# A change to a kernel

A Trainium2 kernel in Tile. Each change is traced through the code before it is run; then its result is given, and at the end why.

## The inputs

From the reference program:

~~~python
D_MODEL = 1024
BATCH = 1
SEQ = 512
DEPTH = 2
GRID_W = 64
CTX_LEN = 256
HEAD_DIM = 64
CONV_W = 512
CONV_K = 31
NA_HEADS = 8
NA_W = NA_HEADS * HEAD_DIM
NA_KH_MAX = 8
NA_KW = 16
NA_QCW = 16
NA_KCW = 32
NA_NCB = GRID_W // NA_QCW
GQA_Q_HEADS = 8
GQA_KV_HEADS = 2
GQA_Q_W = GQA_Q_HEADS * HEAD_DIM
GQA_KV_W = GQA_KV_HEADS * HEAD_DIM
Q_BLOCK = 128
N_BRANCH = 3
FFN_HIDDEN = ((8 * D_MODEL + 767) // 768) * 256
ROPE_THETA = 10000.0
EPS = 1e-6
NEG = -1e30
IN_SPLITS = (2 * CONV_W, NA_W, NA_W, NA_W, GQA_Q_W, GQA_KV_W, GQA_KV_W, N_BRANCH * D_MODEL)
IN_WIDTH = sum(IN_SPLITS)
kernel_name = "hybrid_conv_natten_gqa_diffusion_trunk"
_drawn_inputs = setup_inputs
def setup_inputs(seed: int = 0) -> dict:
    key = jax.random.key(seed)
    ks = jax.random.split(key, 23)
    L, D = DEPTH, D_MODEL
    def nrm(k, shape, s):
        return jax.random.normal(k, shape, jnp.float32) * s
    return {
        "x": nrm(ks[0], (BATCH, SEQ, D), 1.0),
        "c": nrm(ks[1], (BATCH, D), 1.0),
        "ctx": nrm(ks[2], (BATCH, CTX_LEN, D), 1.0),
        "c_ctx": nrm(ks[3], (D,), 1.0),
        "w_mod": nrm(ks[4], (L, D, 6 * D), 0.5 * D ** -0.5),
        "b_mod": nrm(ks[5], (L, 6 * D), 0.01),
        "norm1_g": 1.0 + nrm(ks[6], (L, D), 0.05),
        "norm2_g": 1.0 + nrm(ks[7], (L, D), 0.05),
        "w_in": nrm(ks[8], (L, D, IN_WIDTH), D ** -0.5),
        "conv_w": nrm(ks[9], (L, CONV_K, CONV_W), CONV_K ** -0.5),
        "conv_b": nrm(ks[10], (L, CONV_W), 0.01),
        "conv_ln_g": 1.0 + nrm(ks[11], (L, CONV_W), 0.05),
        "conv_ln_b": nrm(ks[12], (L, CONV_W), 0.01),
        "w_conv_out": nrm(ks[13], (L, CONV_W, D), CONV_W ** -0.5),
        "na_rpb": nrm(ks[14], (L, NA_HEADS, 2 * NA_KH_MAX - 1, 2 * NA_KW - 1), 0.1),
        "w_na_out": nrm(ks[15], (L, NA_W, D), NA_W ** -0.5),
        "q_norm_g": 1.0 + nrm(ks[16], (L, HEAD_DIM), 0.05),
        "k_norm_g": 1.0 + nrm(ks[17], (L, HEAD_DIM), 0.05),
        "w_gqa_out": nrm(ks[18], (L, GQA_Q_W, D), GQA_Q_W ** -0.5),
        "w_out": nrm(ks[19], (L, D, D), D ** -0.5),
        "w_ffn_in": nrm(ks[20], (L, D, 2 * FFN_HIDDEN), D ** -0.5),
        "w_ffn_out": nrm(ks[21], (L, FFN_HIDDEN, D), FFN_HIDDEN ** -0.5),
        "final_g": 1.0 + nrm(ks[22], (D,), 0.05),
    }
def setup_inputs(seed=0):
    import zlib
    import numpy as np
    out = dict(_drawn_inputs(seed))
    spreads = {}
    factors = {'b_mod': 4.298,
     'norm1_g': 6.256,
     'conv_b': 8.0,
     'conv_ln_g': 6.424,
     'conv_ln_b': 8.0,
     'na_rpb': 8.0,
     'q_norm_g': 8.0,
     'k_norm_g': 8.0}
    for name, (base, spread) in spreads.items():
        noise = np.random.default_rng([zlib.crc32(name.encode()), seed]).standard_normal(out[name].shape)
        drawn = base * np.exp(spread * noise) if base else spread * noise
        out[name] = __import__('jax').numpy.asarray(drawn.astype(out[name].dtype))
    for name, factor in factors.items():
        out[name] = (out[name] * factor).astype(out[name].dtype)
    return out
~~~

## The kernel

This version passes the check below. Parts that the changes do not touch are left out, as marked.

~~~python
from contextlib import ExitStack
import concourse.bass as bass
import concourse.tile as tile
from concourse import mybir
from concourse._compat import with_exitstack
from concourse.masks import make_identity
F32 = mybir.dt.float32
F32R = mybir.dt.float32r
AF = mybir.ActivationFunctionType
ALU = mybir.AluOpType
AX = mybir.AxisListType
PSUM = bass.MemoryType.PSUM
DRAM = bass.MemoryType.DRAM
PE = mybir.EngineType.PE
SP = mybir.EngineType.SP
P = 128
DEPTH = 2
D = 1024
KT = D // P
SEQ = 512
CTX = 256
TOK = SEQ + CTX
EPS = 1e-6
NEG = -1e30
NPRE = 3
SKEW = 3
NHID = 22
# ... lines 28 to 34 stand in the diff
NVEC = V_FINAL + 8
def f32(ap):
    return ap.bitcast(F32)
@with_exitstack
def trunk(es: ExitStack, tc: tile.TileContext, xin, cvec, vecs, gq, rope, wmod_s, wmod_r, w_in, w_gqa,
          rpb, w_br, w_out, w_fi, w_fo, out):
    nc = tc.nc
    act, dve, pool, pe, dma = nc.scalar, nc.vector, nc.gpsimd, nc.tensor, nc.sync
    cp = es.enter_context(tc.tile_pool(name="const", bufs=1))
    mp = es.enter_context(tc.tile_pool(name="main", bufs=1))
    dp = es.enter_context(tc.tile_pool(name="spill", bufs=1, space=DRAM))
    pp = es.enter_context(tc.tile_pool(name="psum", bufs=1, space=PSUM))
    NU = TUNE["nu"]
    def unit(name, dt=F32):
        return mp.tile([P, TOK], dt, tag="u", bufs=NU, name=name)
    def wide(name, dt=F32):
        return mp.tile([P, 816], dt, tag="U", bufs=6, name=name)
    def small(name, n):
        return mp.tile([P, n], F32, tag="sm%d" % n, bufs=8, name=name)
    PS_BUFS = dict(zip(("mm", "s", "t", "o"), TUNE["ps"]))
    def psum(tag, name):
        return pp.tile([P, 512], F32, tag=tag, bufs=PS_BUFS[tag], name=name)
    turn = [0]
    def psum_any(name):
        turn[0] += 1
        return psum(("mm", "s", "mm", "s", "s")[turn[0] % 5], name)
# ... lines 61 to 66 left out
    cT = cp.tile([P, KT, 2], F32, name="cT")
    dma.dma_start(cT, cvec)
    vec = cp.tile([P, NVEC], F32, name="vec")
    dma.dma_start(vec, vecs)
    cs = cp.tile([P, KT, 2], F32, name="cs")
    cth = cp.tile([P, KT, 2], F32, name="cth")
    act.activation(cth, cT, AF.Tanh, scale=0.5)
    dve.tensor_scalar(cth, cth, 0.5, 0.5, ALU.mult, ALU.add)
    dve.tensor_mul(cs, cth, cT)
    cs4 = cp.tile([P, KT, 4], F32R, name="cs4")
    dve.tensor_copy(cs4[:, :, 0:2], cs)
    dve.tensor_sub(cs4[:, :, 2:4], cs, f32(cs4[:, :, 0:2]))
    cs0 = cp.tile([P, KT, 4], F32, name="cs0")
# ... lines 80 to 83 left out
    mods = [cp.tile([P, 48, 2], F32, name="mods%d" % l) for l in range(DEPTH)]
    scl1 = [cp.tile([P, KT, 2], F32, name="scl1_%d" % l) for l in range(DEPTH)]
    scl2 = [cp.tile([P, KT, 2], F32, name="scl2_%d" % l) for l in range(DEPTH)]
    hlb = cp.tile([P, DEPTH * 4], F32, name="hlb")
    for l in range(DEPTH):
        dve.tensor_scalar(hlb[:, l * 4:l * 4 + 4], vec[:, l * V_LAYER + V_LB:l * V_LAYER + V_LB + 4],
                          0.5, None, ALU.mult)
    xd = dp.tile([KT, P, TOK], F32, name="xd")
    gd = [dp.tile([24, P, TOK], F32, name="gd%d" % l) for l in range(DEPTH)]
    od = [dp.tile([8, P, TOK], F32, name="od%d" % l) for l in range(DEPTH)]
# ... lines 94 to 97 left out
    def load_w(src, n):
        raw = mp.tile([P, 1024], F32, tag="wraw", bufs=TUNE["rb"], name="wraw")
        dma.dma_start(raw[:, :n], src)
        hi = mp.tile([P, 1024], F32R, tag="whi", bufs=TUNE["wb"], name="whi")
        lo = mp.tile([P, 1024], F32R, tag="wlo", bufs=TUNE["wb"], name="wlo")
        act.copy(hi[:, :n], raw[:, :n])
        last_lo[0] = dve.tensor_sub(lo[:, :n], raw[:, :n], f32(hi[:, :n])).ins
        return hi, lo
    def load_wk(src, k):
        hi, lo = load_w(src, k * P)
        return (hi[:, :k * P].rearrange("p (k f) -> p k f", k=k),
                lo[:, :k * P].rearrange("p (k f) -> p k f", k=k))
    def group_steps(ps, wk, ah, al, c0, c1):
        n = len(ah)
        i = 0
        for k in range(n):
            for w, a in ((wk[0], ah), (wk[0], al), (wk[1], ah)):
                pe.matmul(ps[:, :c1 - c0], w[:, k, :], a[k][:, c0:c1], start=i == 0, stop=i == 3 * n - 1)
                i += 1
            yield 3 * (c1 - c0)
    def drain(steps):
        for _ in steps:
            pass
    def group(*args):
        drain(group_steps(*args))
    def mods_start(sp, blk):
        st = {}
        def load(kk):
            raw = sp.tile([P, 1024], F32, tag="sraw", bufs=6, name="sraw")
            dma.dma_start(raw, wmod_s[blk, kk])
            st[kk] = [(cs0, raw)]
            if kk % 2 == 1:
                hi = sp.tile([P, 1024], F32R, tag="shi", bufs=3, name="shi")
                lo = sp.tile([P, 1024], F32R, tag="slo", bufs=3, name="slo")
                act.copy(hi, raw)
                dve.tensor_sub(lo, raw, f32(hi))
                st[kk] = [(cs4, hi), (cs4, lo)]
        def mul(kk):
            if kk == 0:
                st["ps"] = psum("mm", "mps")
            for i in range(2):
                k = kk * 2 + i
                for j, (c, w) in enumerate(st[kk]):
                    pe.matmul(st["ps"][0:4, :], c[:, k, :], w[:, i * 512:i * 512 + 512],
                              start=k + j == 0, stop=k == KT - 1 and j == 1)
        def fin():
            row = sp.tile([4, 512], F32, tag="srow", bufs=2, name="srow")
            act.copy(row, st["ps"][0:4, :])
            po = psum("t", "mpo")
# ... lines 147 to 157 left out
    def mods_rest(rp, l, blk, nv=2, on_pool=False):
        st = {}
        def piece(k):
            raw = rp.tile([P, 512], F32, tag="mraw", bufs=2, name="mraw")
            dma.dma_start(raw, wmod_r[l, blk, k])
            if k == 0:
                st["a"] = mp.tile([P, 2, 512], F32, tag="macc", bufs=1, name="macc")
            a = st["a"]
            for v in range(nv):
                c = cs[:, k, v:v + 1]
                if on_pool:
                    if k == 0:
                        pool.tensor_scalar(a[:, v, :], raw, c, 1.0, ALU.mult, ALU.mult)
                    else:
                        t = rp.tile([P, 512], F32, tag="mtmp", bufs=1, name="mtmp")
                        pool.tensor_scalar(t, raw, c, 1.0, ALU.mult, ALU.mult)
                        pool.tensor_add(a[:, v, :], a[:, v, :], t)
                elif k == 0:
                    dve.tensor_scalar(a[:, v, :], raw, c, None, ALU.mult)
                else:
                    dve.scalar_tensor_tensor(a[:, v, :], raw, c, a[:, v, :], ALU.mult, ALU.add)
        def fin():
            ps = psum("t", "mps")
            a = st["a"]
# ... lines 182 to 186 left out
            dve.tensor_tensor(mods[l][:, f0:f0 + 4, 0:nv],
                              ps[:, 0:8].rearrange("p (i v) -> p i v", v=2)[:, :, 0:nv],
                              lv(l, V_BM + f0, 4).unsqueeze(2).broadcast_to([P, 4, nv]), ALU.add)
        return [lambda k=k: piece(k) for k in range(KT)] + [None, None, fin]
    def make_scale(dst, l, goff, m0, nv=2):
        for v in range(nv):
            dve.scalar_tensor_tensor(dst[:, :, v], mods[l][:, m0:m0 + 8, v], 1.0, lv(l, goff, 8),
                                     ALU.add, ALU.mult)
    def col_power(acc, offs, scale, name):
        n = len(offs)
        ps = psum("t", "ss")
        for j, o in enumerate(offs):
            pe.matmul(ps[:, j:j + 1], acc[:, o:o + P], ones[:, 0:1], start=True, stop=True)
        return power(ps, n, scale, name)
    def power(ps, n, scale, name):
        v = small(name + "v", 24)
        dve.tensor_scalar(v[:, :n], ps[:, :n], scale, EPS, ALU.mult, ALU.add)
# ... lines 204 to 206 left out
    def bcast_diag(r, n):
        dg = unit("dg")
        dve.tensor_tensor(dg[:, :n * P].rearrange("p (n t) -> p n t", t=P),
                          ident.unsqueeze(1).broadcast_to([P, n, P]),
                          r[:, :n].unsqueeze(2).broadcast_to([P, n, P]), ALU.mult)
        return dg
    def bcast_mm(dg, n, tag, name):
        res = []
        for c0 in range(0, n * P, 512):
            c1 = min(c0 + 512, n * P)
            ps = psum(tag, name)
            pe.matmul(ps[:, :c1 - c0], ones, dg[:, c0:c1], start=True, stop=True)
            res.append((ps, c0, c1))
        return res
    def bcast_cols(r, n, tag, name):
        return bcast_mm(bcast_diag(r, n), n, tag, name)
    def square_acc(xt, acc, f, c0, c1):
        if f == 0:
            act.activation(acc[:, c0:c1], xt[:, c0:c1], AF.Square)
        else:
# ... lines 227 to 261 stand in the diff
          tc.manual_schedule(engines={PE, SP, mybir.EngineType.DVE, mybir.EngineType.Activation,
                                      mybir.EngineType.Pool})):
        acc = unit("acc")
        xts = []
        blks = [mods_start(sp, blk) for blk in (0, 2, 1, 3)]
        def load_x(f):
            xt = unit("x0")
            dma.dma_start(xt, xin[f])
            square_acc(xt, acc, f, 0, TOK)
            xts.append(xt)
        rb = unit("rb")
        st = {}
        def r_part(i):
            if i == 0:
                st["r"] = col_power(acc, [j * P for j in range(TOK // P)], 1.0 / D, "n")
            elif i == 1:
                st["dg"] = bcast_diag(st["r"], TOK // P)
            else:
                for ps, c0, c1 in bcast_mm(st["dg"], TOK // P, "s", "nbc"):
                    act.copy(rb[:, c0:c1], ps[:, :c1 - c0])
        xr = {}
        H = [], []
        def xr_part(k, eng):
            xr[k] = unit("xr")
            eng.tensor_mul(xr[k], xts[k], rb)
        def norm_part(k):
            h, lo = unit("hh", F32R), unit("hl", F32R)
            t = xr[k]
            for c0, c1, v in BOTH:
                sc, sh = scl1[0][:, k, v:v + 1], mods[0][:, k, v:v + 1]
                if v == 0:
                    dve.tensor_scalar(t[:, c0:c1], t[:, c0:c1], sc, sh, ALU.mult, ALU.add)
                else:
                    act.activation(t[:, c0:c1], t[:, c0:c1], AF.Identity, bias=sh, scale=sc)
            act.copy(h, t)
            dve.tensor_sub(lo, t, f32(h))
            H[0].append(h)
            H[1].append(lo)
        kv0 = [psum(q, "gq") for q in ("mm", "s", "s", "mm", "mm", "o")]
        def kv_part(k0):
            for k in range(k0, k0 + 4):
                wh, wl = w2_first[k // 4]
                o = (k % 4) * 256
                for t, ps in enumerate(kv0):
                    for i, (a, w) in enumerate(((H[0][k], wh), (H[0][k], wl), (H[1][k], wh))):
                        pe.matmul(ps[:, :256], a[:, t * P:(t + 1) * P], w[:, o:o + 256],
                                  start=k + i == 0, stop=k == KT - 1 and i == 2)
        order = ("x0 x1 x2 x3 x4 x5 x6 x7 s0 s1 s2 s3 t0 t1 r0 t2 t3 s4 s5 t4 f0 r1 t5 r2 p0 p2 p4 p6 d1 s6 s7 w0 t6 t7 d3 "
                 "s8 s9 t8 f1 d5 s10 s11 t9 t10 t11 s12 s13 n0 d7 s14 s15 t12 f2 n1 t13 t14 t15 n2 f3 n3 g0 n4 n5 n6 n7 g4")
        for q in order.split():
            kind, i = q[0], int(q[1:])
            if kind == "w":
                w2_first = [load_w(w_gqa[0, 2, i], 1024) for i in range(2)]
            elif kind == "x":
                load_x(i)
            elif kind == "r":
                r_part(i)
            elif kind == "n":
                norm_part(i)
            elif kind in "dp":
                xr_part(i, dve if kind == "d" else pool)
            elif kind == "f":
                blks[i][2]()
            elif kind == "g":
                kv_part(i)
            else:
                blks[i // 4]["st".index(kind)](i % 4)
    for l in range(DEPTH):
# ... lines 330 to 336 stand in the diff
                while n > 0 and bg:
                    b = bg.pop(0)
                    if b is None:
                        return
                    b()
                    n -= 1
        def bg_all():
            while bg:
                bg_step(len(bg))
        hh, hl = H
        mrg = {}
        def load_branch(sl):
            yield 0
            h, lo, o = unit("aoh", F32R), unit("aol", F32R), unit("aor")
            dma.dma_start(o[:, :TQ], od[l][sl - 4, :, :TQ])
            act.copy(h[:, :TQ], o[:, :TQ])
            dve.tensor_sub(lo[:, :TQ], o[:, :TQ], f32(h[:, :TQ]))
            mrg["o", sl] = (h, lo)
        def branch(f, b):
            fp, fi = f // 2, f % 2
            if fi == 0 or ("w", fp, b) not in mrg:
                mrg["w", fp, b] = load_wk(w_br[l, b, fp], 8)
            w = mrg["w", fp, b]
            if b == 0:
                mrg["y", f] = unit("ys")
            y = mrg["y", f]
            tg = unit("tg")
            dma.dma_start(tg[:, :TQ], gd[l][b * 8 + f, :, :TQ])
            wk = (w[0][:, fi * 4:fi * 4 + 4, :], w[1][:, fi * 4:fi * 4 + 4, :])
            src = [mrg["o", b * 4 + k] for k in range(4)]
            for c0, c1 in ranges(TQ):
                ps = psum_any("br")
                yield from group_steps(ps, wk, [q[0] for q in src], [q[1] for q in src], c0, c1)
                if b == 0:
                    dve.scalar_tensor_tensor(y[:, c0:c1], tg[:, c0:c1], 1.0, ps[:, :c1 - c0], ALU.add, ALU.mult)
                else:
# ... lines 373 to 378 stand in the diff
            dma.dma_start(rraw, rope)
            rr = rraw.rearrange("p (t z d) -> p t z d", t=6, z=2)
            tabs = []
            for i, sc in ((0, 0.125), (2, 1.0)):
                tb = unit("rtab")
                tv = tb.rearrange("p (t z d) -> p t z d", t=6, z=2)
                for z in range(2):
                    g = gt[:, i + z, :].unsqueeze(1).broadcast_to([P, 6, 64])
                    dve.scalar_tensor_tensor(tv[:, :, z, :], rr[:, :, z, :], sc, g, ALU.mult, ALU.mult)
                tabs.append(tv)
            def rope_norm(raw, tok0, ntok, nh, tab):
                n = ntok * nh
                sq = unit("rsq")
                act.activation(sq[:, :n * 64], raw[:, :n * 64], AF.Square)
                ss = small("rss", 24)
                dve.tensor_reduce(ss[:, :n], sq[:, :n * 64].rearrange("p (n d) -> p n d", d=64), AX.X, ALU.add)
                dve.tensor_scalar(ss[:, :n], ss[:, :n], 1.0 / 64, EPS, ALU.mult, ALU.add)
# ... lines 396 to 398 left out
                dve.tensor_tensor(rv, rv, r[:, :n].unsqueeze(2).broadcast_to([P, n, 64]), ALU.mult)
                r4 = raw.rearrange("p (t h d) -> p t h d", t=ntok, h=nh)
                tb = unit("rtb")
                t4 = tb[:, :n * 64].rearrange("p (t h d) -> p t h d", t=ntok, h=nh)
                nlat = 0
                for t in range(ntok):
                    if tok0 + t >= 4:
                        continue
                    nlat += 1
                    x5 = r4[:, t].rearrange("p h (z s d) -> p h z s d", z=2, s=2)
                    y5 = t4[:, t].rearrange("p h (z s d) -> p h z s d", z=2, s=2)
                    s5 = tab[:, tok0 + t, 1, :].rearrange("p (z s d) -> p z s d", z=2, s=2)
                    for s in range(2):
                        dve.tensor_tensor(
                            y5[:, :, :, s, :], x5[:, :, :, 1 - s, :],
                            s5[:, :, s, :].unsqueeze(1).broadcast_to([P, nh, 2, 16]), ALU.mult)
                for t in range(ntok):
                    cc = tab[:, tok0 + t, 0, :].unsqueeze(1).broadcast_to([P, nh, 64])
                    dve.tensor_tensor(r4[:, t], r4[:, t], cc, ALU.mult)
# ... lines 418 to 436 stand in the diff
                    act.copy(hi[:, c0:c1], ps[:, :n])
                    dve.tensor_sub(lo[:, c0:c1], ps[:, :n], f32(hi[:, c0:c1]))
                else:
                    act.activation(hi[:, c0:c1], ps[:, :n], AF.Copy, scale=scale)
                    dve.scalar_tensor_tensor(lo[:, c0:c1], ps[:, :n], scale, f32(hi[:, c0:c1]),
                                             ALU.mult, ALU.subtract)
            def stack_q(hi, lo, T):
                res = []
                for h in range(2):
                    q = unit("qs", F32R)
                    dma.dma_start(f32(q)[0:64, :T], f32(hi)[h * 64:h * 64 + 64, :T])
                    dma.dma_start(f32(q)[64:128, :T], f32(lo)[h * 64:h * 64 + 64, :T])
                    res.append(q)
                return res
            def stack_k(hi, lo):
                res = []
                for h in range(2):
                    pr = []
                    for src in (hi, lo):
                        k = unit("ks", F32R)
                        dma.dma_start(f32(k)[0:64], f32(src)[h * 64:h * 64 + 64])
                        dma.dma_start(f32(k)[64:128], f32(src)[h * 64:h * 64 + 64])
                        pr.append(k)
                    res.append(pr)
                return res
            def transpose_pair(src, T, tag):
                hi = unit("th", F32R)
                lo = unit("tl", F32R)
                for c0, c1 in ranges(T):
                    ps = psum(tag, "tp")
                    for t in range(c0 // P, c1 // P):
# ... lines 468 to 482 stand in the diff
                dve.tensor_tensor(gv[t // 3][:, t % 3, :, 1, :], vps, f32(gv[t // 3][:, t % 3, :, 0, :]),
                                  ALU.subtract)
            rope_norm(kraw, 0, 6, 2, tabs[1])
            gk = []
            def turn_k():
                gk.extend(stack_k(*transpose_pair(lambda t: kraw[:, t * P:(t + 1) * P], TOK, "s")))
            gq_st = {}
            plan = []
            def next_w():
                while len(plan) > 0 and len(ready) < 2:
                    ready.append(plan.pop(0)())
                return ready.pop(0)
            ready = []
            def gqa_q_chunk(ch):
                steps = []
                def tok(t):
                    if t == 0:
                        gq_st["w"] = load_gqa(ch) if ch == 0 else next_w()
                        gq_st["raw"] = [unit("qraw") for _ in range(2)]
                    ps = psum(FIRST[t % 5] if ch == 0 else "mm", "gq")
                    yield from gqa_steps(ps, gq_st["w"], t)
                    act.copy(gq_st["raw"][t // 3][:, (t % 3) * 256:(t % 3) * 256 + 256], ps[:, :256])
# ... lines 505 to 512 left out
                def turn_pair(pr):
                    yield 0
                    raw = gq_st["raw"]
                    hi, lo = transpose_pair(
                        lambda t: raw[t // 3][:, (t % 3) * 256 + pr * P:(t % 3) * 256 + pr * P + P], TQ,
                        "s" if ch == 0 else "mm")
                    gq_st[ch * 2 + pr] = stack_q(hi, lo, TQ)
                def rope_norm_q1(raw1):
                    rope_norm(raw1[:, 0:256], 3, 1, 4, tabs[0])
                def tok_fin(t):
                    yield from tok(t)
# ... lines 524 to 527 left out
            q0 = gqa_q_chunk(0)
            for step in q0[0]:
                drain(step())
            UW = TQ + 2 * PAD + (0 if last else PAD)
            YW = UW - 2 * PAD
            utiles, ytiles = [], []
            def utile(name):
                return wide(name)[:, :UW]
            def conv_taps(j, t):
                if t == 0:
                    ytiles.append(utile("y"))
                u, y = utiles[j], ytiles[j]
                w = lv(l, V_CW + j * TAPS + t)
                if t == 0:
                    dve.tensor_scalar(y[:, :YW], u[:, 0:YW], w, lv(l, V_CB + j), ALU.mult, ALU.add)
# ... lines 543 to 545 left out
            def glu_gate(j):
                sg = sgs[j] = unit("sg")
                wk = load_wk(w_in[l, 4 + j], KT)
# ... lines 549 to 553 left out
            def glu_value(j):
                sg = sgs[j]
# ... lines 556 to 560 left out
                wk = load_wk(w_in[l, j], KT)
# ... lines 562 to 574 left out
            def ln_bcast(dg, name):
                bc = bcast_mm(dg, len(offs), "mm", "lbc")
# ... lines 577 to 619 left out
                dve.scalar_tensor_tensor(y[:, :YW], y[:, :YW], lv(l, V_LG + j), ln["rb"][:, :YW],
                                         ALU.mult, ALU.mult)
# ... lines 622 to 650 left out
            def na_pair(p):
                st = {}
# ... lines 653 to 694 left out
            def gate(g):
                st = {}
# ... lines 697 to 708 left out
            def unit_s(u, qi):
                K = u["k"]
                for qt in (u["qt"][qi],):
# ... lines 712 to 719 left out
                    if u["kind"] == "na":
                        k0 = 64 * (0, 1, 3, 4)[qt]
# ... lines 722 to 733 left out
                    elif u["kind"] == "gqa":
                        s1 = psum("s", "s")
                        score(s1, 0, SEQ)
                        s2 = psum("s", "s")
# ... lines 738 to 755 left out
            def unit_t(u, qi):
                nk = u["w"] // P
# ... lines 758 to 771 left out
            def unit_v(u):
# ... lines 773 to 778 left out
                if u["kind"] == "na":
                    seq = [(u["v"][SEQ + (k - 2) * P][:, h], m[:, :, k, :], c, 256) for k in (2, 3) for m in (hv, lw)]
                    for qi, qt in enumerate(u["qt"]):
                        k0 = 64 * (0, 1, 3, 4)[qt]
                        seq += [(u["v"][k0 + k * P][:, h], m[:, qi, k, :], c + qi * P, P)
                                for k in (0, 1) for m in (hv, lw)]
                else:
                    nk = u["w"] // P
                    vs = u["v"]
                    seq = [(vs(k), m[:, :, k, :], c, 256) for k in range(nk) for m in (hv, lw)]
# ... lines 789 to 809 left out
            def head_units(kind, p, sub, get):
                res = []
# ... lines 812 to 819 left out
            def gqa_get(p, sub):
                def get(u):
# ... lines 822 to 824 left out
                    k0 = 4 if u["kind"] == "ctx" else 0
# ... lines 826 to 848 left out
            def add(steps, label=None):
# ... lines 850 to 871 left out
            q1 = gqa_q_chunk(1)
# ... lines 873 to 898 left out
            done, cur, spent, bg0 = [0], [None], [0], [0]
            cols = 3 * KT * (24 * TQ + NTQ * 256 + 4 * (TQ + 2 * TOK)) + 4 * 9 * P
            nu = len(units)
# ... lines 902 to 917 left out
            def pull(cols):
                while spent[0] < cols:
                    if advance() is None:
                        return
            AHEAD = TUNE["ahead"]
            def start(i, qi):
                if i >= nu:
                    return
                u = units[i]
                if qi == 0:
                    fill_to(need[units[min(i + AHEAD, nu - 1)]["need"]])
                    u["get"](u)
                unit_s(u, qi)
            with tc.manual_schedule(engines={PE}):
                for q in TUNE["seq"].split():
# ... lines 933 to 935 left out
                    elif kind == "v":
                        glu_value(i)
                    elif kind == "k":
                        turn_k()
                    elif kind == "q":
                        drain(q0[1][i]())
                    elif kind == "s":
                        start(i // 2, i % 2)
                    else:
                        bg_step(i)
                bg0[0] = len(bg)
                for i, u in enumerate(units):
                    a = cols * i // (nu - 3)
                    b = cols // (nu - 3)
# ... lines 950 to 960 left out
                    if i == nu - 4:
                        fill_to(att_fills)
                        bg_all()
                fill_to(len(fills))
        with tc.tile_pool(name="mrg%d" % l, bufs=1) as gp:
            for sl in (4, 5, 6):
                drain(load_branch(sl))
            yh, yl = [], []
            for f in range(KT):
                for b in ((1,) if f < NPRE else (0, 2, 1)):
                    drain(branch(f, b))
                y = mrg["y", f]
                h = gp.tile([P, TOK], F32R, tag="yhl", bufs=16, name="yh")
                lo = gp.tile([P, TOK], F32R, tag="yhl", bufs=16, name="yl")
                act.activation(h[:, :TQ], y[:, :TQ], AF.Copy, scale=0.5)
                dve.scalar_tensor_tensor(lo[:, :TQ], y[:, :TQ], 0.5, f32(h[:, :TQ]), ALU.mult, ALU.subtract)
                yh.append(h)
# ... lines 978 to 997 stand in the diff
                for blk in (10, 11):
                    bg += mods_rest(fp_, 0, blk)
                for blk in range(10):
                    bg += mods_rest(fp_, 1, blk, 2 if blk < 4 else 1)
                    if blk == 3:
                        bg.append(lambda: make_scale(scl1[1], 1, V_N1, 8))
                    if blk == 9:
                        bg.append(lambda: make_scale(scl2[1], 1, V_N2, 32, 1))
            else:
# ... lines 1007 to 1072 stand in the diff
    a = {k: np.asarray(v) for k, v in i.items()}
    perm = np.arange(SEQ).reshape(8, 8, 8).transpose(1, 0, 2).reshape(-1)
    def c(t):
        return np.ascontiguousarray(t)
    def fm(t):
        return t.T.reshape(KT, P, -1)
    d = {}
    d["xin"] = c(np.concatenate([fm(a["x"][0][perm]), fm(a["ctx"][0])], axis=2))
    d["cvec"] = c(np.stack([a["c"][0], a["c_ctx"]], -1).reshape(KT, P, 2).transpose(1, 0, 2))
    def cols(t, n):
        return t.reshape(n, P).T
    vs = []
    for l in range(L):
        vs += [cols(a["norm1_g"][l], 8), cols(a["norm2_g"][l], 8), cols(a["conv_b"][l], 4),
               cols(a["conv_ln_g"][l], 4), cols(a["conv_ln_b"][l], 4),
               a["conv_w"][l].reshape(TAPS, 4, P).transpose(2, 1, 0).reshape(P, 4 * TAPS),
               cols(a["b_mod"][l], 48)]
    vs.append(cols(a["final_g"], 8))
# ... lines 1091 to 1093 left out
    d["gq"] = c(np.broadcast_to(g4[:, None], (L, P, 4, 64)))
    freqs = np.power(np.float32(10000.0), -np.arange(0, 32, 2, dtype=np.float32) / np.float32(32))
    tabs = np.zeros((TOK, 2, 64), np.float32)
    tabs[:, 0] = 1.0
    for half, pos in ((0, perm // 64), (1, perm % 64)):
# ... lines 1099 to 1101 left out
        tabs[:SEQ, 0, b:b + 16] = co
        tabs[:SEQ, 0, b + 16:b + 32] = co
        tabs[:SEQ, 1, b:b + 16] = -si
        tabs[:SEQ, 1, b + 16:b + 32] = si
    d["rope"] = c(tabs.reshape(6, P, 2, 64).transpose(1, 0, 2, 3).reshape(P, TOK))
    wm = a["w_mod"]
    d["wmod_s"] = c(wm[0, :, :2048].reshape(4, 2, P, 4, 512).transpose(3, 0, 2, 1, 4).reshape(4, 4, P, 1024))
    d["wmod_r"] = c(wm.reshape(L, KT, P, 12, 512).transpose(0, 3, 1, 2, 4))
    def ftiles(w):
        n = w.shape[2] // P
        return w.reshape(L, KT, P, n, P).transpose(0, 3, 2, 1, 4).reshape(L, n, P, KT * P)
# ... lines 1113 to 1115 left out
    d["w_gqa"] = c(g.transpose(0, 4, 1, 3, 2, 5).reshape(L, 3, 2, P, 1024))
# ... lines 1117 to 1122 left out
    for n in (0, 1, 3):
# ... lines 1124 to 1129 left out
        pats.append(pad[:, :, dr, dc])
# ... lines 1131 to 1133 left out
    d["w_out"] = c(ftiles(a["w_out"]))
    d["w_fi"] = c(ftiles(a["w_ffn_in"]).reshape(L, 2, NHID, P, 1024).transpose(0, 2, 1, 3, 4))
    d["w_fo"] = c(a["w_ffn_out"].reshape(L, NHID, P, KT, P).transpose(0, 3, 2, 1, 4))
    return d, perm
def kernel(**inputs):
# ... lines 1139 to 1143 left out
    args = {k: nc.dram_tensor(k, v.shape, mybir.dt.from_np(v.dtype), kind="ExternalInput").ap()
            for k, v in arrays.items()}
    args["out"] = nc.dram_tensor("out", (KT, P, SEQ), F32, kind="ExternalOutput").ap()
# ... lines 1147 to 1150 left out
    res = np.empty((1, SEQ, D), np.float32)
    res[0, perm] = o.T
    return res
~~~

## The check

Each version is built for the chip and then run in the instruction-level simulator with its race detector on. The run must end, and the outputs must be finite and agree with the reference within bounds. A version can fail by a data race, a semaphore race, a deadlock, NaN or inf, wrong values, a read of memory that it has not written, or a refusal by the build. The simulator fills memory that was never written with NaN and refuses most reads of bytes that still belong to an earlier tile. Tile gives a tile its slot at its first write; tiles of one tag take their slots in the order in which the code first writes them, while other ready work may be reordered; a deadlock over slots is found when the kernel is built. The race detector takes semaphore waits and drains, with what follows from them, as order. Queue order serves between TensorE's matmuls and transposes, except in the row-tile case below; on another engine it does not order a compute instruction's write after an earlier compute instruction's read, whatever the distance. It also counts as data races, when nothing orders them, two engines on one PSUM bank and 32-partition quadrant, reads included; two matmuls from different row tiles of one tiling mode into one bank and quadrant; and two Pool instructions in which different Q7 cores both read or both write the same 16 partitions, the cores being counted from each operand's start partition. A wait on an engine's compute instruction covers its earlier compute instructions. Most reads of SBUF or PSUM bytes last written under another tensor's name are refused, padding included.

## Change 1, to the kernel above

~~~diff
--- before.py
+++ after.py
@@ -28,7 +28,7 @@
 HID_CHUNKS = ((0, 8), (8, 7), (15, 7))
 TAPS = 31
 PAD = 15
-TUNE = dict(nu=31, hid=14, ahead=0, ps=(3, 2, 2, 1), rb=2, seq="g0 v0 k0 b5 g1 q0 v1 b5 g2 s0 v2 s1 b5 g3 s2 v3 q1 b15 s3", ub=6, mp=False, bgp=1.2, gp=(4, 4, 4, 4), wb=3, bgi=1)
+TUNE = dict(nu=31, hid=14, ahead=0, ps=(3, 2, 2, 1), rb=2, seq="g0 v0 k0 b5 g1 q0 v1 b5 g2 s0 v2 s1 b5 g3 s2 v3 q1 b15 s3", ub=6, mp=False, bgp=1.2, gp=(4, 4, 4, 4), wb=3, hk=(3, 0, 2, 4, 2, 5))
 V_N1, V_N2, V_CB, V_LG, V_LB, V_CW, V_BM = 0, 8, 16, 20, 24, 28, 152
 V_LAYER = 200
 V_FINAL = DEPTH * V_LAYER
@@ -227,35 +227,53 @@
             sq = unit("sq")
             act.activation(sq[:, c0:c1], xt[:, c0:c1], AF.Square)
             dve.tensor_add(acc[:, c0:c1], acc[:, c0:c1], sq[:, c0:c1])
-    def norm_mod(xts, acc, segs, l, scl, m0, H=None):
-        lo_c, hi_c = segs[0][0], segs[-1][1]
-        n = (hi_c - lo_c) // P
-        r = col_power(acc, [lo_c + j * P for j in range(n)], 1.0 / D, "n")
-        bc = bcast_cols(r, n, "s", "nbc")
-        if H is None:
-            H = [], []
+    def seg_sums(acc, c0, c1):
+        return col_power(acc, [c0 + j * P for j in range((c1 - c0) // P)], 1.0 / D, "n")
+    def norm_seg(xts, r, seg, l, scl, m0, H):
+        c0, c1, v = seg
+        ps = bcast_cols(r, (c1 - c0) // P, "s", "nbc")[0][0]
         for k in range(KT):
             t = unit("nt")
             if len(H[0]) <= k:
                 H[0].append(unit("hh", F32R))
                 H[1].append(unit("hl", F32R))
             h, lo = H[0][k], H[1][k]
-            for c0, c1, v in segs:
-                ps, b0 = [(q, lo_c + q0) for q, q0, q1 in bc if lo_c + q0 <= c0 < lo_c + q1][0]
-                dve.scalar_tensor_tensor(t[:, c0:c1], xts[k][:, c0:c1], scl[:, k, v:v + 1],
-                                         ps[:, c0 - b0:c1 - b0], ALU.mult, ALU.mult)
-                sh = mods[l][:, m0 + k, v:v + 1]
-                act.activation(h[:, c0:c1], t[:, c0:c1], AF.Identity, bias=sh)
-                dve.scalar_tensor_tensor(lo[:, c0:c1], t[:, c0:c1], sh, f32(h[:, c0:c1]), ALU.add, ALU.subtract)
-        return H
+            dve.scalar_tensor_tensor(t[:, c0:c1], xts[k][:, c0:c1], scl[:, k, v:v + 1], ps[:, :c1 - c0],
+                                     ALU.mult, ALU.mult)
+            sh = mods[l][:, m0 + k, v:v + 1]
+            act.activation(h[:, c0:c1], t[:, c0:c1], AF.Identity, bias=sh)
+            dve.scalar_tensor_tensor(lo[:, c0:c1], t[:, c0:c1], sh, f32(h[:, c0:c1]), ALU.add, ALU.subtract)
+    def weave(gens, hooks):
+        live, n = list(gens), 0
+        while live:
+            live = [g for g in live if next(g, None) is not None]
+            if n in hooks:
+                hooks[n]()
+            n += 1
+    def skewed_out(segs, T, load, mul, done, norms):
+        s0, s1 = segs
+        whole = [s1, s0] if s0[2] != s1[2] else [(0, T, 0)]
+        n0 = KT - SKEW
+        wks = {}
+        for f in range(n0):
+            wk = load(f)
+            for q in whole:
+                drain(mul(f, wk, q))
+                done(f, q)
+        for f in range(n0, KT):
+            wks[f] = load(f)
+            drain(mul(f, wks[f], s0))
+            done(f, s0)
+        for f in range(n0, KT):
+            hooks = {}
+            if f == n0:
+                hooks = {TUNE["hk"][0]: norms[0][0]}
+            elif f == n0 + 1:
+                hooks = {TUNE["hk"][1]: norms[0][1]}
+            weave([mul(f, wks[f], s1)], hooks)
+            done(f, s1)
     def ranges(T):
         return [(c0, min(c0 + 512, T)) for c0 in range(0, T, 512)]
-    def skewed(segs, T, skew=True):
-        if not skew:
-            return [(f, q, None) for f in range(KT) for q in segs]
-        whole = segs if segs[0][2] != segs[1][2] else [(0, T, 0)]
-        res = [(f, q, None) for f in range(KT - SKEW) for q in whole]
-        return res + [(f, q, q if f == KT - 1 else None) for q in segs for f in range(KT - SKEW, KT)]
     BOTH = [(0, SEQ, 0), (SEQ, TOK, 1)]
     w2_first = []
     with (tc.tile_pool(name="start", bufs=1) as sp,
@@ -330,7 +348,7 @@
         last = l == DEPTH - 1
         TQ = SEQ if last else TOK
         NTQ = TQ // P
-        segs = [(0, 256, 0), (256, SEQ, 0)] if last else BOTH
+        segs = [(0, 256, 0), (256, SEQ, 0)] if last else [(SEQ, TOK, 1), (0, SEQ, 0)]
         bg = []
         def bg_step(n, after=None):
             with tc.issue_after(after or last_lo[0]):
@@ -373,6 +391,25 @@
                     dve.scalar_tensor_tensor(tg[:, c0:c1], tg[:, c0:c1], 1.0, ps[:, :c1 - c0], ALU.add, ALU.mult)
                     pool.tensor_add(y[:, c0:c1], y[:, c0:c1], tg[:, c0:c1])
         with tc.tile_pool(name="att%d" % l, bufs=1) as ap:
+            FIRST = ("mm", "s", "s", "mm", "s")
+            def load_gqa(ch):
+                return [load_w(w_gqa[l, ch, i], 1024) for i in range(2)]
+            def gqa_steps(ps, w2, t):
+                i = 0
+                for k in range(KT):
+                    wh, wl = w2[k // 4]
+                    o = (k % 4) * 256
+                    for a, w in ((hh, wh), (hh, wl), (hl, wh)):
+                        pe.matmul(ps[:, :256], a[k][:, t * P:(t + 1) * P], w[:, o:o + 256],
+                                  start=i == 0, stop=i == 3 * KT - 1)
+                        i += 1
+                    yield 3 * 256
+            if l:
+                w2 = load_gqa(2)
+                kv0 = [psum(q, "gq") for q in ("mm", "mm", "mm", "s", "o", "t")]
+                weave([gqa_steps(kv0[t], w2, t) for t in (4, 5)], {TUNE["hk"][4]: norms[1][0], TUNE["hk"][5]: norms[1][1]})
+                weave([gqa_steps(kv0[t], w2, t) for t in range(4)], {})
+                manual.__exit__(None, None, None)
             gt = ap.tile([P, 4, 64], F32, tag="gt", bufs=1, name="gt")
             dma.dma_start(gt, gq[l])
             rraw = unit("rraw")
@@ -418,19 +455,6 @@
                 if nlat:
                     w = nlat * nh * 64
                     dve.tensor_add(raw[:, :w], raw[:, :w], tb[:, :w])
-            FIRST = ("mm", "s", "s", "mm", "s")
-            def load_gqa(ch):
-                return [load_w(w_gqa[l, ch, i], 1024) for i in range(2)]
-            def gqa_steps(ps, w2, t):
-                i = 0
-                for k in range(KT):
-                    wh, wl = w2[k // 4]
-                    o = (k % 4) * 256
-                    for a, w in ((hh, wh), (hh, wl), (hl, wh)):
-                        pe.matmul(ps[:, :256], a[k][:, t * P:(t + 1) * P], w[:, o:o + 256],
-                                  start=i == 0, stop=i == 3 * KT - 1)
-                        i += 1
-                    yield 3 * 256
             def split2(ps, hi, lo, c0, c1, scale=None):
                 n = c1 - c0
                 if scale is None:
@@ -468,15 +492,10 @@
                         pe.transpose(ps[:, t * P - c0:t * P - c0 + P], src(t), ident)
                     split2(ps, hi, lo, c0, c1)
                 return hi, lo
-            w2 = load_gqa(2) if l else w2_first
             kraw = unit("kraw")
             gv = [unit("gv", F32R).rearrange("p (t h z d) -> p t h z d", t=3, h=2, z=2) for _ in range(2)]
             for t in range(6):
-                if l == 0:
-                    ps = kv0[t]
-                else:
-                    ps = psum(FIRST[t % 5], "gq")
-                    drain(gqa_steps(ps, w2, t))
+                ps = kv0[t]
                 act.copy(kraw[:, t * P:(t + 1) * P], ps[:, 0:P])
                 vps = ps[:, P:2 * P].rearrange("p (h d) -> p h d", h=2)
                 act.copy(gv[t // 3][:, t % 3, :, 0, :], vps)
@@ -978,20 +997,32 @@
                 yl.append(lo)
             xts = [unit("xn") for _ in range(KT)]
             acc = unit("acc")
-            H = None
-            wks = {}
-            for f, (c0, c1, v), end in skewed(segs, TQ):
-                if f not in wks:
-                    wks[f] = load_wk(w_out[l, f], KT)
-                xo = gp.tile([P, SEQ], F32, tag="xo", bufs=2, name="xo")
+            H = [], []
+            NL, XT, AC = l, xts, acc
+            def load_o(f):
+                return load_wk(w_out[l, f], KT)
+            def mul_o(f, wk, seg):
+                c0, c1, _ = seg
+                xo = mrg["xo", f, c0] = gp.tile([P, SEQ], F32, tag="xo", bufs=2, name="xo")
                 dma.dma_start(xo[:, :c1 - c0], xin[f, :, c0:c1] if l == 0 else xd[f, :, c0:c1])
-                ps = psum_any("wo")
-                group(ps, wks[f], yh, yl, c0, c1)
-                dve.scalar_tensor_tensor(xts[f][:, c0:c1], ps[:, :c1 - c0], mods[l][:, 16 + f, v:v + 1],
-                                         xo[:, :c1 - c0], ALU.mult, ALU.add)
-                square_acc(xts[f], acc, f, c0, c1)
-                if end:
-                    H = norm_mod(xts, acc, [end], l, scl2[l], 24, H)
+                ps = mrg["po", f, c0] = psum_any("wo")
+                yield from group_steps(ps, wk, yh, yl, c0, c1)
+            def done_o(f, seg):
+                c0, c1, v = seg
+                dve.scalar_tensor_tensor(XT[f][:, c0:c1], mrg["po", f, c0][:, :c1 - c0], mods[l][:, 16 + f, v:v + 1],
+                                         mrg["xo", f, c0][:, :c1 - c0], ALU.mult, ALU.add)
+                square_acc(XT[f], AC, f, c0, c1)
+            def norms_of(segs, scl, m0, nl):
+                res = []
+                for q in segs:
+                    st = {}
+                    res.append((lambda q=q, st=st: st.update(r=seg_sums(AC, q[0], q[1])),
+                                lambda q=q, st=st: norm_seg(XT, st["r"], q, nl, scl, m0, H)))
+                return res
+            manual = tc.manual_schedule(engines={PE})
+            manual.__enter__()
+            norms = norms_of(segs, scl2[l], 24, l)
+            skewed_out(segs, TQ, load_o, mul_o, done_o, norms)
         hh, hl = H
         with tc.tile_pool(name="ffn%d" % l, bufs=1) as fp_:
             if not last:
@@ -1007,66 +1038,103 @@
                 for blk in (10, 11):
                     bg += mods_rest(fp_, 1, blk, 1)
             slots = [6 if last else 3 * (NHID - 7) + 8 * 2]
+            hid = {}
+            def hidden(i):
+                if i not in hid:
+                    hid[i] = dict(sg=fp_.tile([P, TOK], F32, tag="sg", bufs=2, name="sg"),
+                                  h=fp_.tile([P, TOK], F32R, tag="hid", bufs=TUNE["hid"], name="hidh"),
+                                  lo=wide("hidl", F32R) if i % 2 else
+                                  fp_.tile([P, TOK], F32R, tag="hid", bufs=TUNE["hid"], name="hidl"))
+                return hid[i]
+            def gate_f(i, c0, c1, tag=None):
+                d = hidden(i)
+                if "wg" not in d:
+                    d["wg"] = load_wk(w_fi[l, i, 0], KT)
+                ps = psum(tag, "fg") if tag else psum_any("fg")
+                yield from group_steps(ps, d["wg"], hh, hl, c0, c1)
+                act.activation(d["sg"][:, c0:c1], ps[:, :c1 - c0], AF.Silu)
+            def up_f(i, c0, c1, tag=None):
+                d = hidden(i)
+                if "wu" not in d:
+                    d["wu"] = load_wk(w_fi[l, i, 1], KT)
+                ps = psum(tag, "fu") if tag else psum_any("fu")
+                yield from group_steps(ps, d["wu"], hh, hl, c0, c1)
+                sg, h, lo = d["sg"], d["h"], d["lo"]
+                dve.tensor_mul(sg[:, c0:c1], ps[:, :c1 - c0], sg[:, c0:c1])
+                act.copy(h[:, c0:c1], sg[:, c0:c1])
+                d["done"] = dve.tensor_sub(lo[:, c0:c1], sg[:, c0:c1], f32(h[:, c0:c1])).ins
+            def load_f(f):
+                wk = load_wk(w_fo[l, f, :, k0:k0 + nk, :], nk)
+                bg_step(-(-len(bg) // max(1, slots[0])))
+                slots[0] -= 1
+                return wk
+            def mul_f(f, wk, seg):
+                c0, c1, _ = seg
+                ps = mrg["pf", f, c0] = psum_any("fo")
+                yield from group_steps(ps, wk, gh, gl, c0, c1)
+            def done_f(f, seg):
+                c0, c1, v = seg
+                dve.scalar_tensor_tensor(XT[f][:, c0:c1], mrg["pf", f, c0][:, :c1 - c0], mods[l][:, 40 + f, v:v + 1],
+                                         XT[f][:, c0:c1], ALU.mult, ALU.add)
+                if lastc:
+                    square_acc(XT[f], AC, f, c0, c1)
+                    if not last and v == 0:
+                        dma.dma_start(xd[f, :, c0:c1], XT[f][:, c0:c1])
             for ci, (k0, nk) in enumerate(HID_CHUNKS):
                 lastc = ci == len(HID_CHUNKS) - 1
-                gh, gl = [], []
+                if ci == 0:
+                    for (c0, c1, _), tags, hooks in ((segs[0], ("o", "mm", "t"), {TUNE["hk"][2]: norms[1][0],
+                                                                      TUNE["hk"][3]: norms[1][1]}),
+                                                     (segs[1], ("mm",) * 3, {})):
+                        weave([gate_f(0, c0, c1, tags[0]), up_f(0, c0, c1, tags[1]), gate_f(1, c0, c1, tags[2])], hooks)
+                    manual.__exit__(None, None, None)
+                    for c0, c1 in ranges(TQ):
+                        drain(up_f(1, c0, c1))
                 for i in range(k0, k0 + nk):
-                    rs = [(c0, c1) for c0, c1, v in segs] if i < 3 else ranges(TQ)
-                    sg = fp_.tile([P, TOK], F32, tag="sg", bufs=2, name="sg")
-                    wk = load_wk(w_fi[l, i, 0], KT)
-                    for c0, c1 in rs:
-                        ps = psum_any("fg")
-                        group(ps, wk, hh, hl, c0, c1)
-                        act.activation(sg[:, c0:c1], ps[:, :c1 - c0], AF.Silu)
-                    wk = load_wk(w_fi[l, i, 1], KT)
-                    h = fp_.tile([P, TOK], F32R, tag="hid", bufs=TUNE["hid"], name="hidh")
-                    lo = (wide("hidl", F32R) if i % 2 else
-                          fp_.tile([P, TOK], F32R, tag="hid", bufs=TUNE["hid"], name="hidl"))
-                    for c0, c1 in rs:
-                        ps = psum_any("fu")
-                        group(ps, wk, hh, hl, c0, c1)
-                        dve.tensor_mul(sg[:, c0:c1], ps[:, :c1 - c0], sg[:, c0:c1])
-                        act.copy(h[:, c0:c1], sg[:, c0:c1])
-                        done = dve.tensor_sub(lo[:, c0:c1], sg[:, c0:c1], f32(h[:, c0:c1])).ins
-                    gh.append(h)
-                    gl.append(lo)
-                    if i >= TUNE["bgi"]:
-                        bg_step(-(-3 * len(bg) // max(1, slots[0])), done)
+                    if i >= 2:
+                        for c0, c1 in ranges(TQ):
+                            drain(gate_f(i, c0, c1))
+                        for c0, c1 in ranges(TQ):
+                            drain(up_f(i, c0, c1))
+                    if i >= 1:
+                        bg_step(-(-3 * len(bg) // max(1, slots[0])), hid[i]["done"])
                     slots[0] -= 3
-                if lastc:
-                    acc = unit("acc")
-                    bg_all()
-                    H = None
-                wks = {}
-                for f, (c0, c1, v), end in skewed(segs if lastc else [(c0, c1, v) for v, (c0, c1) in
-                                                                      enumerate(ranges(TQ))], TQ, lastc):
-                    if f not in wks:
-                        wks[f] = load_wk(w_fo[l, f, :, k0:k0 + nk, :], nk)
-                        bg_step(-(-len(bg) // max(1, slots[0])))
-                        slots[0] -= 1
-                    ps = psum_any("fo")
-                    group(ps, wks[f], gh, gl, c0, c1)
-                    dve.scalar_tensor_tensor(xts[f][:, c0:c1], ps[:, :c1 - c0], mods[l][:, 40 + f, v:v + 1],
-                                             xts[f][:, c0:c1], ALU.mult, ALU.add)
-                    if not lastc:
-                        continue
-                    square_acc(xts[f], acc, f, c0, c1)
-                    if not last:
-                        if v == 0:
-                            dma.dma_start(xd[f, :, c0:c1], xts[f][:, c0:c1])
-                        if end:
-                            H = norm_mod(xts, acc, [end], 1, scl1[1], 0, H)
-                    elif end:
-                        c0, c1, _ = end
-                        n = (c1 - c0) // P
-                        r = col_power(acc, [c0 + j * P for j in range(n)], 1.0 / D, "fn")
-                        ps = bcast_cols(r, n, "s", "fbc")[0][0]
-                        for q in range(KT):
+                gh = [hid[i]["h"] for i in range(k0, k0 + nk)]
+                gl = [hid[i]["lo"] for i in range(k0, k0 + nk)]
+                if not lastc:
+                    for f in range(KT):
+                        wk = load_f(f)
+                        for v, (c0, c1) in enumerate(ranges(TQ)):
+                            drain(mul_f(f, wk, (c0, c1, v)))
+                            done_f(f, (c0, c1, v))
+                    continue
+                AC = unit("acc")
+                bg_all()
+                H = [], []
+                manual = tc.manual_schedule(engines={PE})
+                manual.__enter__()
+                if not last:
+                    norms = norms_of(segs, scl1[1], 0, 1)
+                else:
+                    def final(q, st):
+                        c0, c1, _ = q
+                        ps = bcast_cols(st["r"], (c1 - c0) // P, "s", "fbc")[0][0]
+                        for k in range(KT):
                             o = unit("of")
-                            dve.scalar_tensor_tensor(o[:, :c1 - c0], xts[q][:, c0:c1],
-                                                     vec[:, V_FINAL + q:V_FINAL + q + 1], ps[:, :c1 - c0],
+                            dve.scalar_tensor_tensor(o[:, :c1 - c0], XT[k][:, c0:c1],
+                                                     vec[:, V_FINAL + k:V_FINAL + k + 1], ps[:, :c1 - c0],
                                                      ALU.mult, ALU.mult)
-                            dma.dma_start(out[q, :, c0:c1], o[:, :c1 - c0])
+                            dma.dma_start(out[k, :, c0:c1], o[:, :c1 - c0])
+                    norms = []
+                    for q in segs:
+                        st = {}
+                        norms.append((lambda q=q, st=st: st.update(r=seg_sums(AC, q[0], q[1])),
+                                      lambda q=q, st=st: final(q, st)))
+                skewed_out(segs, TQ, load_f, mul_f, done_f, norms)
+                if last:
+                    norms[1][0]()
+                    norms[1][1]()
+                    manual.__exit__(None, None, None)
 def layout(i):
     import numpy as np
     L = DEPTH
~~~

### Trace

**Step 1. The hunks, in order.**
- `TUNE`: `bgi=1` goes, `hk=(3, 0, 2, 4, 2, 5)` comes; slot counts (`nu=31`, `ps=(3,2,2,1)`, `wb=3`, `rb=2`) stay.
- `norm_mod` splits into `seg_sums` (tag `t`) and `norm_seg` (tag `s`, units `dg`, `nt`, `hh`, `hl`). `weave` and `skewed_out` replace `skewed`.
- `segs` of layer 0 becomes `[(512,768,1),(0,512,0)]`.
- Layer 1's k/v projection moves to the top of the attention block, into `kv0` on `mm mm mm s o t`, with the second normalization hooked in.
- `gqa_steps`, `load_gqa` and `FIRST` move up; the `t` loop now only evacuates `kv0`.
- The output projection becomes generators, under a PE manual schedule entered by hand.
- The FFN's gate 0, up 0 and gate 1 are woven; the rest and the FFN output use generators.

**Step 2. Do the hooks fire, and at the right data?** `mul_o` yields 8 times, `mul_f` in the last chunk 7 times (`nk=7`), `gate_f`, `up_f` and `gqa_steps` 8 times. Yield values are 768 or 1536, so `is not None` holds. Hook numbers 3, 0, 2, 4, 2, 5 all lie within those passes, so each normalization half is emitted once. The first pair hangs on `f == n0` and `f == n0 + 1`, that is f=5 and f=6.

**Step 3. `skewed_out`, layer 0, by hand.** s0=(512,768,1), s1=(0,512,0), `whole=[s1,s0]`. For f=0..4 both ranges run through `done`. For f=5,6,7 s0 runs; then acc columns 512:768 hold all eight squares. Only then does f=5's s1 start, and after its pass 3 `seg_sums(AC,512,768)` reads exactly those columns. f=6, pass 0, writes h and lo at 512:768. All `xn` columns in s0 exist by then. In layer 1, `whole=[(0,512,0)]` covers both halves for f=0..4, and s0=(0,256,0) covers the first half for f=5..7. `square_acc` with f=0 writes acc first in both cases. Nothing unwritten is read.

**Step 4. Weight slots: can `wks` jam `whi` and `wlo`?** f=5,6,7 hold three pairs at once, and `wb=3`. No fourth load precedes f=5's s1 product in PE order. The next loads (`wg0`, or `load_gqa(2)`) come after f=7 in code and take slots as f=5..7 finish. The FFN weave holds wg0, wu0, wg1: three again. `up_f(1)` asks for wu1 only after the second weave has ended all three. `wraw` is read only by the split, so two suffice. No cycle.

**Step 5. PSUM under fixed PE order.** `mul(6)` may hold one `s` bank while `nbc` asks for one; two exist, and f=5's bank is emptied by `done`, emitted earlier and depending on a finished product and its `xo` load. In the FFN's first weave, `o`, `mm`, `t` are open, the hook at 2 takes the second `t`, the hook at 4 takes an `s`. The second weave takes `mm` three times; three slots, and the first weave's `mm` is released by `dve.tensor_mul`, whose Silu input was emitted just before it. In layer 1, `kv0[4]` and `kv0[5]` hold `o` and one `t`; `ss` takes the other `t`, `nbc` an `s`. Then `mm mm mm s` opens. No PSUM is asked for between that and the six evacuations, which follow `rope` setup that uses no PE. Every interleaved group has its own bank, so a `start` clearing a whole bank's bits, which the Trainium skill's PSUM page states, harms no neighbour; `ss` has single-matmul columns that never accumulate.

**Step 6. Unit slots.** At f=6's hook: 8 `xn`, acc, and 16 `hh`/`hl` make 25 of 31, leaving six for `dg`, `nt`, `sq`. At the end of layer 0 the old 16 h tiles have had their last read in chunk 2's gates and ups, before the new ones. In layer 1's attention, 25 remain until the second `norm_seg`; `rraw`, two `rtab`, `kraw`, two `gv` fit when `xn` and acc are released. The waits end without needing a later tile.

**Step 7. Late-bound names.** `AC`, `XT`, `H` are read when the lambdas run. Output norms: `norms[1]` runs in chunk 0, before `AC = unit("acc")` and `H = [], []` of the last chunk. FFN norms of layer 0: `norms[1]` runs at the top of layer 1, before layer 1 rebinds `XT, AC`. `q`, `st` are defaults; `scl`, `m0`, `nl` are arguments, so `scl1[1], 0, 1` stay fixed. `hh, hl = H` binds the lists, already eight long after `norms[0][1]`. `st` in the last branch shadows the start-phase dictionary, whose readers have already run.

**Step 8. Order of h columns and consumers.** FFN layer 0, first weave reads h at 512:768, written by `norms[0][1]`; the second reads 0:512, after the hook. Attention t=4,5 read 512:768 first; t=0..3 read 0:512 after the hook at 5. Layer 1's FFN uses (0,256) then (256,512) likewise. Is the modulation legal for v=1 in layer 1? `blk < 4` gets two columns, covering `mods[1]` 0..15 and `scl1[1]`; layer 1's FFN uses v=0 only.

**Step 9. Hidden tiles and background work.** Gate 0's Silu is emitted before up 0's multiply in pass 8, as `live` keeps order. `up_f(1)` covers all ranges, and gate 1 had both. First writes of `hid` go h0, lo0, h1, lo1: chunk 0 uses 12 of 14, and later ones wait on chunk 0's output products, which precede them. `sg` 2 waits for `sg` 0's last use in `up_f(0)`. Background blocks 10 and 11 must fill `mods[0]` 40..47 before `done_f`: 134 entries, slots 58 at i=1, steps of 7, 7, then the `None` returns; block 10's `fin` comes at i=4, block 11's at i=7. That precedes the first `done_f`. `bg_all()` empties the list before the last chunk, so no background PE work enters that manual region.

**Step 10. Manual schedule pairing.** Enter in output projection 0, exit in FFN 0 chunk 0; enter in the last chunk, exit at layer 1's `if l`; the same in layer 1, ending at `if last`. Pairs never nest in each other, though they cross pool boundaries. Tiles of a closed pool (`yh`, `xo`, `hid`) have no access emitted after its closing. How the builder treats the crossing is not printed; no verdict rests on it.

**Step 11. DRAM.** Layer 1 reads `xd` only at 0:512; `done_f` stores v=0, which is 0:512 for every f in `whole` and in s1. The final norm writes `out` for both halves, the second through the closing `norms[1]` calls.

**Step 12. Weighing.** The riskiest new access is layer 1's t=4,5 product on h columns 512:768 while 0:512 is still unwritten. It closes on `norms[0][1]` being emitted at f=6 for `segs[0]=(512,768,1)`. Slot counts close exactly for `whi` and `mm`. The crossing of manual scope and pools is the remaining doubt. The forecast is a pass.

Verdict before the run: it passes the check (chance of passing: 82 in 100).

### Result

The version passed the check.

## Why change 1 passed

A near version deadlocked:

~~~text
DeadlockException: Deadlock detected!
Tile whi_9057 (needed by I-9059, InstTensorCopy from kernel.py::103) is waiting for a slot of tag 'whi' (without tag= or offset=, a tile's tag is its name) of pool 'main' (bufs=3); all of that tag's slots are held by whi_8830, whi_8840, whi_8853.
Tile mraw_9126 (needed by I-9127, InstDMACopy from kernel.py::162) is waiting for a slot of tag 'mraw' (without tag= or offset=, a tile's tag is its name) of pool 'ffn0' (bufs=2); all of that tag's slots are held by mraw_9117, mraw_9122.
[cut]
~~~

From that version to this one:

~~~diff
--- before.py
+++ after.py
@@ -1084,5 +1084,5 @@
                 lastc = ci == len(HID_CHUNKS) - 1
                 if ci == 0:
-                    for (c0, c1, _), tags, hooks in ((segs[0], "ott", {TUNE["hk"][2]: norms[1][0],
+                    for (c0, c1, _), tags, hooks in ((segs[0], ("o", "mm", "t"), {TUNE["hk"][2]: norms[1][0],
                                                                       TUNE["hk"][3]: norms[1][1]}),
                                                      (segs[1], ("mm",) * 3, {})):
~~~

The place where the near version breaks is the first FFN weave. Three matmul groups stay open in a fixed PE order, and `norms[1][0]`, hooked at pass 2, puts `col_power`'s `ss` matmuls in their midst. `ss` takes tag `t`, which has two slots under `ps=(3, 2, 2, 1)`. The line `("o", "mm", "t")` leaves one `t` free: gate 0 holds `o`, up 0 `mm`, gate 1 `t`.

In the near version `"ott"` gives both `t` slots to up 0 and gate 1. Neither is read out until its eight steps end, and those later steps sit behind `ss` in the manual PE order. `ss` waits for the slots, and the groups wait for `ss`.

The printed message shows what likely follows from that. Three `whi` tiles (likely wg0, wu0, wg1) stay held by products that never finish, so the next weight split waits, and background `mraw` loads queue up too. No `t` entry appears in the part printed; the sole changed line ties it.

The deciding rule comes from the code: slot counts plus `tc.manual_schedule(engines={PE})`. The build finds the cycle, so no program reaches a chip.

The trace in hindsight. The forecast was right. Step 5 decided it: "`o`, `mm`, `t` are open, the hook at 2 takes the second `t`" is the count the near version breaks. One step has a false detail. Step 9 says "First writes of `hid` go h0, lo0, h1, lo1"; `lo1` is `wide("hidl", F32R)`, tag `U`, because i is odd. Its total of 12 of 14 still holds: eight `h` and four even `lo`. The same step's "before the last chunk" is loose: `bg_all()` is called inside the last chunk, after its hidden tiles and before `manual.__enter__()`, so its conclusion about the manual region stands. The 134 entries, 58 slots and `fin` at i=4 and i=7 recount correctly. Step 12 ranked the layer 1 product as riskiest; the near run points to the FFN weave instead. The pass settles step 10's doubt about manual scopes crossing pools for this build.

To carry over. When matmul groups are interleaved under a manual PE order and a hook issues further PE work among them, count the PSUM slots of each tag held by the open groups and check that the hook's own tag still has a free one.
